# A change to a kernel

A Trainium2 kernel in raw Bass. Each change is traced through the code before it is run; then its result is given, and at the end why.

## The inputs

From the reference program:

~~~python
D_MODEL = 1024
BATCH = 1
SEQ = 512
DEPTH = 1
CTX_LEN = 256
GRID_W = 64
EXPAND = 2
D_INNER = EXPAND * D_MODEL
D_FOURIER = D_INNER // 4
FOURIER_GROUP = 64
N_FOURIER_GROUPS = D_FOURIER // FOURIER_GROUP
D_SSD = D_INNER - D_FOURIER
SSD_HEAD_DIM = 64
N_SSD_HEADS = D_SSD // SSD_HEAD_DIM
N_BC_GROUPS = 4
HEADS_PER_GROUP = N_SSD_HEADS // N_BC_GROUPS
D_STATE = 128
CONV_K = 3
CONV_CH = D_SSD + 2 * N_BC_GROUPS * D_STATE
CHUNK = 128
D_PROJ = 2 * D_FOURIER + D_SSD + CONV_CH + 2 * N_SSD_HEADS
PROJ_SPLITS = (D_FOURIER, 2 * D_FOURIER, 2 * D_FOURIER + D_SSD, 2 * D_FOURIER + D_SSD + CONV_CH)
EPS = 1e-6
DEPTH_2 = 2
HEAD_DIM = 64
HG_HEADS = 4
HG_WIDTH = HG_HEADS * HEAD_DIM
HG_CHUNK = 64
ATT_HEADS = 8
ATT_KV_HEADS = 2
ATT_WIDTH = ATT_HEADS * HEAD_DIM
ATT_KV_WIDTH = ATT_KV_HEADS * HEAD_DIM
WINDOW = 128
ROPE_THETA = 10000.0
SG_GROUPS = 4
SG_WIDTH = SG_GROUPS * HEAD_DIM
SG_CHUNK = 128
MIX_WIDTH = HG_WIDTH + ATT_WIDTH + SG_WIDTH
D_FF = 2816
N_NORMS = 8
def setup_inputs(seed=0):
    out = dict(first_inputs(seed))
    for name, value in second_inputs(seed + 1).items():
        if name != "x":
            out[name + "_2"] = value
    return out
def setup_inputs(seed=0):
    import zlib
    import numpy as np
    out = dict(_drawn_inputs(seed))
    spreads = {}
    factors = {'ctx': 8.0,
     'c_ctx': 8.0,
     'conv_b': 4.689,
     'd_skip': 4.04,
     'ssd_norm_w': 2.971,
     'b_fourier': 24.215,
     'attn_sinks_2': 8.0,
     'sg_ln_gain_2': 3.16,
     'hgrn_norm_gain_2': 3.584}
    for name, (base, spread) in spreads.items():
        noise = np.random.default_rng([zlib.crc32(name.encode()), seed]).standard_normal(out[name].shape)
        drawn = base * np.exp(spread * noise) if base else spread * noise
        out[name] = __import__('jax').numpy.asarray(drawn.astype(out[name].dtype))
    for name, factor in factors.items():
        out[name] = (out[name] * factor).astype(out[name].dtype)
    return out
~~~

## The kernel

This version passes the check below. Parts that the changes do not touch are left out, as marked.

~~~python
from contextlib import ExitStack
import numpy as np
import concourse.bass as bass
from concourse import mybir
F32 = mybir.dt.float32
F32R = mybir.dt.float32r
I32 = mybir.dt.int32
U8 = mybir.dt.uint8
ALU = mybir.AluOpType
ACT = mybir.ActivationFunctionType
AX = mybir.AxisListType
P = 128
SEQ = 512
CTX = 256
HALF = SEQ // 2
D = 1024
KT = D // P
EPS = 1e-6
SLOTS = 3
ADA_SLOTS = 7
ADA_SPLIT = 4
TURNED = 7
# ... lines 23 to 26 left out
UNIT = 8
# ... lines 28 to 44 left out
ADA_T = 3 * KT
# ... lines 46 to 49 left out
DT0, B0, XS0, C0, U0, ZF0, IN1A_T = 0, 1, 5, 17, 21, 25, 29
# ... lines 51 to 62 left out
WHOLE_UNITS = ADA_T * KT // UNIT
ADA_UNITS = WHOLE_UNITS * 2 // 3
ADA_WHOLE = (3, 5, 7, 9, 11, 13)
ADA_SLOT = {0: 0, 1: 1, 2: 2, 4: 3, 6: 0, 8: 1, 10: 2, 12: 3, 14: 2, 15: 3}
# ... lines 67 to 76 left out
    bank, earlier, last, ring = [], [], {}, 0
# ... lines 78 to 103 left out
    def done(self, name, *keys, bank_of=None):
        s = self.sem(name)
        self.n[name] += 1
        for key in keys:
            assert (name, key) not in self.values, (name, key)
            self.values[name, key] = self.n[name]
        if bank_of is not None:
            self.freed[bank_of] = (name, self.n[name])
        return s, 1
    def after(self, name, key):
        if self.counted is None:
            return self.sem(name), 1
        return self.sem(name), self.counted[0][name, key]
# ... lines 117 to 122 left out
C_ID, C_ONE, C_BLK, C_ROT, C_TRI, C_BELOW = range(0, 6 * P, P)
# ... lines 124 to 161 left out
P1_NORM, P1_ADA, P1_CONV, P1_CB, P1_SSD, P1_BF = 0, 8, 32, 32 + 180, 32 + 180 + 20, 32 + 180 + 32
P1_FIN, P1_C, P1_D, P1_DTB = P1_BF + 4, P1_BF + 12, P1_BF + 28, P1_BF + 52
P1_COLS = P1_DTB + 2
def build(nc, a, out, counted, stages):
    first_block, first_tile, units = stream_plan(stages)
    acc_of, earlier = accumulators(stages)
    ctx = ExitStack()
    with ctx:
        ev = Events(nc, ctx, counted)
        done, after, bank_free = ev.done, ev.after, ev.bank_free
        base = -(-nc.sbuf_base // 32) * 32
        def at(name, offset, shape, dt=F32):
            return nc.alloc_sbuf_tensor_at(name, [P, *shape], dt, offset=base + offset)
        def loads(*names):
            return {n: ctx.enter_context(nc.semaphore(f"loaded_{n}")) for n in names}
        KB = 1024
# ... lines 178 to 184 left out
        CONST = 96 * KB
        DYN = CONST + 15 * KB
        table = at("table", CONST, [C_COLS])
        masks = at("masks", CONST + 5 * KB, [len(LEVELS) + 1, P], U8)
        below = at("below", CONST + 4128, [P], U8)
        dt_tok = at("dt_tok", CONST + 4256, [4, HEADS])
        ident2 = at("ident2", CONST + 4640, [64], F32R)
        pairs = at("pairs", CONST + 13 * KB + 1536, [64], F32R)
        masks_f = at("masks_f", DYN + 28 * KB, [len(LEVELS) + 1, P])
        par2 = at("par2", CONST + 6 * KB, [DEPTH, P2_COLS])
        lower = at("lower", CONST + 6 * KB + 640, [DEPTH, 2, 2])
        small = at("small", CONST + 6 * KB + 704, [80])
        cos_t = at("cos_t", CONST + 7 * KB, [SEQ])
        sin_t = at("sin_t", CONST + 9 * KB, [SEQ])
        inv_rms = at("inv_rms", CONST + 11 * KB, [SEQ])
        sq_sum = at("sq_sum", CONST + 13 * KB, [SEQ])
        tmp = [at(f"tmp{i}", DYN + 88 * KB + 2 * KB * i, [SEQ]) for i in range(3)]
        SM = DYN + 94 * KB
# ... lines 203 to 246 left out
        cum = at("cum", CONST + 7 * KB, [SEQ + CTX])
        dft_c = at("dft_c", CONST + 10 * KB, [2 * P])
        tot_diag = at("tot_diag", CONST + 11 * KB, [4, DT_ROWS])
# ... lines 250 to 267 left out
        bias_rows = at("bias_rows", CONST + 13 * KB, [DT_ROWS // 16, P], F32R)
        bias_pieces = at("bias_pieces", DYN + 86 * KB, [DT_ROWS // 16, P])
        states = at("states", CONST + 7 * KB, [2, GC])
        y_part = at("y_part", CONST + 10 * KB, [2, GC])
        mix_hi2 = at("mix_hi2", DYN, [MIX_T - KT, SEQ], F32R)
        mix_lo2 = at("mix_lo2", DYN + 16 * KB, [MIX_T - KT, SEQ], F32R)
        par1 = at("par1", SM, [P1_COLS])
        mod = at("mod", SM + 1216, [ADA_T, 2])
# ... lines 276 to 278 left out
        ctx_w_tok = at("ctx_w_tok", SM + 2240, [2, DT_ROWS])
        dt_small = at("dt_small", SM + 2624, [8])
        ada_raw = [at(f"ada_raw{i}", o, [UNIT, P]) for i, o in
                   enumerate((36 * KB, 40 * KB, 44 * KB, DYN + 72 * KB, DYN + 76 * KB, DYN + 36 * KB, DYN + 88 * KB))]
# ... lines 283 to 290 stand in the diff
        ctx_total = at("ctx_total", DYN + 27 * KB, [CTX])
        ple_raw = at("ple_raw", DYN + 16 * KB, [PLE_T, SEQ])
        ple_hi = at("ple_hi", DYN + 20 * KB, [PLE_T, SEQ], F32R)
        ple_lo = at("ple_lo", DYN + 24 * KB, [PLE_T, SEQ], F32R)
        diagonal = [at(f"diagonal{i}", DYN + 92 * KB + KB * i, [2, P]) for i in range(2)]
        ident = table[:, C_ID:C_ID + P]
        ones = table[:, C_ONE:C_ONE + P]
        blk64 = table[:, C_BLK:C_BLK + P]
        rot = table[:, C_ROT:C_ROT + P]
        banks = ctx.enter_context(nc.psum_tensor("banks", [P, 8, SEQ], F32))
        bank = [banks[:, i] for i in range(8)]
        acc = bank
        norm_bank = bank[4]
        mix_bank = bank[5:]
        rot_bank = [bank[i] for i in (2, 7, 4, 7, 6)]
# ... lines 306 to 312 stand in the diff
        unit_split = ctx.enter_context(nc.semaphore("unit_split"))
        ld = loads("par1", "ctx", "dft_c", "dft_t", "x_again", "table", "masks", "par2", "pos", "h", *[f"mix{i}" for i in range(DEPTH)],
                   *[f"ple{i}" for i in range(DEPTH)])
        stored = ctx.enter_context(nc.semaphore("stored"))
        block = ctx.enter_context(nc.Block())
        def ada_loaded(u):
            return ada_landed[u % ADA_SLOTS], 16 * (u // ADA_SLOTS + 1)
        def unit_loaded(u):
            return raw_loaded[u % SLOTS], 16 * ((u - WHOLE_UNITS) // SLOTS + 1)
        split_units = units - WHOLE_UNITS
# ... lines 323 to 327 left out
        def _(sp):
            for u in range(WHOLE_UNITS):
                if u in (12, 16):
# ... lines 331 to 337 stand in the diff
                    sp.wait_ge(unit_split, r * SLOTS + (i + 1 - SLOTS))
                    sp.dma_start(raw[:, i], a["stream"][r * SLOTS + (WHOLE_UNITS + i)]).then_inc(raw_loaded[i], 16)
            for k in range(0, KT, 2):
                sp.wait_ge(*after("h_new", ("last", k + 1)))
                sp.dma_start(out[:, k:k + 2], h[:, k:k + 2]).then_inc(stored, 16)
            sp.wait_ge(stored, 16 * (KT // 2))
        @block.gpsimd
        def _(pool):
            unit_high = ev.sem("unit_high")
            split = [WHOLE_UNITS]
# ... lines 348 to 351 left out
            def low_parts(upto):
                while split[0] < upto:
                    u = split[0]
                    pool.wait_ge(unit_high, u + 1 - WHOLE_UNITS)
                    low_part(u % SLOTS).then_inc(unit_split, 1)
                    split[0] += 1
            def own_terms(g):
                pool.wait_ge(*after("cb_diag", ("x_own", g)))
                pool.tensor_tensor(y_tok[g][:, :, :].rearrange("p i (h f) -> p i h f", f=64),
                                   x_tok[:, :, g * GC:(g + 1) * GC].rearrange("p i (h f) -> p i h f", f=64),
                                   dt_tok[:, :, 6 * g:6 * g + 6].unsqueeze(3).broadcast_to([P, 4, 6, 64]), ALU.mult)\
# ... lines 363 to 375 left out
            for v in range(-6, HEADS):
                g, j = divmod(v + 6, 6)
                if g < GROUPS:
# ... lines 379 to 382 left out
                    elif j <= 4:
# ... lines 384 to 388 left out
            def low_rounds(upto):
                low_parts(min(upto, split[0] + (WHOLE_UNITS - split[0]) % SLOTS))
                begin, end = (split[0] - WHOLE_UNITS) // SLOTS, (upto - WHOLE_UNITS) // SLOTS
                if begin < end:
# ... lines 393 to 396 left out
                    split[0] = WHOLE_UNITS + end * SLOTS
                low_parts(upto)
            low_parts(WHOLE_UNITS + SLOTS * -(-(units_at("out1", 0) + 1 - WHOLE_UNITS) // SLOTS))
# ... lines 400 to 406 left out
        def units_to(q):
            layer, n = q
            return first_block[(("gu", layer, 0), ("in2", layer), ("gu", layer, 1), ("gate", layer))[n]] // UNIT
        @block.scalar
        def _(act):
            cast, last_copy = [WHOLE_UNITS], []
            def high_parts(upto):
                while cast[0] < min(upto, units):
                    u = cast[0]
                    act.wait_ge(*unit_loaded(u))
                    if u >= WHOLE_UNITS + SLOTS:
                        act.wait_ge(*after("product", ("unit", u - SLOTS)))
                    act.activation(whi[:, u % SLOTS], raw[:, u % SLOTS], ACT.Copy)\
                        .then_inc(*done("unit_high", ("unit", u)))
                    cast[0] += 1
            def tile_ready(stage, m, k):
                used = (first_block[stage] + (m + 1) * k) // UNIT
                high_parts(used + SLOTS - 1)
                act.wait_ge(*after("product", (stage, m)))
# ... lines 426 to 437 left out
            def inverse_halves(key):
                for e in range(2):
                    dst = inv_rms[:, e * HALF:e * HALF + HALF]
                    act.wait_ge(*after("summed", (key, e)))
                    act.activation(dst, bank[4 + e][:, 0:HALF], ACT.Ln, scale=1.0 / D, bias=eps).then_inc(*done("log", (key, e)))
# ... lines 443 to 466 left out
            def inverse_root(*sums):
                for key, n, src, dst in sums:
                    act.wait_ge(*after("summed", key))
# ... lines 470 to 523 left out
            def attention_masks(layer):
                act.activation(ident_r[:], ident, ACT.Copy)
                act.activation(mask_r[:], table[:, C_AMASK:C_AMASK + 2 * P], ACT.Copy, scale=1.0 / SCALE)\
                    .then_inc(*done("att_exp", (layer, "mask")))
            def attention(layer):
# ... lines 529 to 550 left out
                for i in range(16 + 2):
# ... lines 552 to 558 left out
                    elif i in (2, 3):
                        gating_high(layer, i - 2)
                    elif i in (7, 10):
# ... lines 562 to 580 left out
            def first_block_act():
                act.dma_start(par1[:, :], a["par1"]).then_inc(ld["par1"], 16)
                act.dma_start(h[:, :, :], a["x"].rearrange("p (k t) -> p k t", t=SEQ)).then_inc(ld["h"], 16)
# ... lines 584 to 590 stand in the diff
                log_and_exp()
                def ada_high(u):
                    act.wait_ge(*ada_loaded(u))
                    if u in ADA_BEFORE:
                        act.wait_ge(*after("product", ("unit", ADA_BEFORE[u])))
# ... lines 596 to 607 stand in the diff
                        act.wait_ge(*after("start_step", ("x_normed", k // 4)))
                    act.activation(x_scaled[:, k], x_scaled[:, k], ACT.Identity, bias=mod[:, k, 0:1], scale=in_scale[:, k, 0:1])\
                        .then_inc(*done("in_high", ("x_in", k)))
# ... lines 611 to 624 left out
                inverse_root(("x", D, norm_bank[:], norm_bank[:]))
                ada_high(6)
                inverse_root(("ctx", D, mix_bank[0][:, 0:CTX], mix_bank[0][:, 0:CTX]))
                ada_high(8)
                rows_out(0)
                ada_high(10)
                rows_out(1)
                rows_out(2)
                high_parts(WHOLE_UNITS + 1)
# ... lines 634 to 639 left out
                rows_out(3)
                modulated(2)
                modulated(3)
                high_parts(WHOLE_UNITS + 2)
# ... lines 644 to 654 stand in the diff
                    tile_ready("in1a", m, KT)
                    t = first_tile["in1a"] + m
                    if m == DT0:
                        act.activation(dt_raw[:, 0:SEQ], acc[acc_of[t]][:], ACT.Identity, bias=par1[:, P1_DTB:P1_DTB + 1])\
                            .then_inc(*done("dt_raw", 0, bank_of=t))
                        act.activation(dt_raw[:, SEQ:], ctx_bank[0][:, 0:CTX], ACT.Identity,
                                       bias=par1[:, P1_DTB:P1_DTB + 1]).then_inc(*done("dt_raw", 1))
                    elif U0 <= m < ZF0:
                        act.activation(u_in[:, m - U0], acc[acc_of[t]][:], ACT.Copy).then_inc(*done("u", m - U0, bank_of=t))
                    elif m >= ZF0:
                        act.activation(zf[:, m - ZF0], acc[acc_of[t]][:], ACT.Silu).then_inc(*done("zf", m - ZF0, bank_of=t))
                    if B0 + 1 <= m <= U0:
                        conv_out(m - 1)
                    if B0 + 2 <= m:
                        conv_tokens(m - 2)
                    if m == U0:
                        act.wait_ge(*after("conv_out", C0 + 3))
                        act.dma_start(dft_t[:, :, :], a["dft_t"].rearrange("p (i t) -> p i t", t=SEQ)).then_inc(ld["dft_t"], 16)
                    if m == U0 + 1:
# ... lines 674 to 690 left out
                for n in range(2 * GROUPS):
                    g, d = divmod(n, 2)
# ... lines 693 to 697 left out
                for v in range(-6, HEADS):
                    g, j = divmod(v + 6, 6)
# ... lines 700 to 713 left out
                    if g < GROUPS and j % 2:
                        m = 3 * g + j // 2
                        t = first_tile["in1b"] + m
                        act.wait_ge(*after("product", ("in1b", m)))
# ... lines 718 to 720 left out
                    if v == 0:
                        act.wait_ge(*after("dt_step", ("dt_rows", 0)))
                        act.dma_start(pos[:].bitcast(I32), a["positions"].broadcast_to([P, SEQ])).then_inc(ld["pos"], 16)
# ... lines 724 to 737 left out
                    if v >= 0 and v % 6 == 0:
                        act.wait_ge(*after("zs", v // 2 + 2))
                        act.activation(zs[:, v // 2:v // 2 + 3], zs[:, v // 2:v // 2 + 3], ACT.Silu).then_inc(*done("zs_silu", v // 6))
# ... lines 741 to 752 left out
                for m in range(KT):
                    if m < OUT1_LEADS:
                        high_parts(first_block["out1"] // UNIT + OUT1_LEADS * MIX_T // UNIT + SLOTS - 1)
                        act.wait_ge(*after("product", ("out1", m)))
# ... lines 757 to 764 left out
            def conv_out(m):
# ... lines 766 to 768 left out
                if m >= C0:
                    act.activation(c_x[:, n], buf[:, 0:SEQ], ACT.Silu, bias=b).then_inc(*done("conv_out", m))
                elif m < XS0:
                    act.activation(b_x[:, n], buf[:, 0:SEQ], ACT.Silu, bias=b)
                    act.activation(buf[:, SEQ:], buf[:, SEQ:], ACT.Silu, bias=b).then_inc(*done("conv_out", m))
                else:
                    act.activation(buf[:, :], buf[:, :], ACT.Silu, bias=b).then_inc(*done("conv_out", m))
            def conv_tokens(m):
# ... lines 777 to 785 left out
                act.activation(dst, mix_bank[2][:, 0:CTX].rearrange("p (i f) -> p i f", f=P), ACT.Copy)\
                    .then_inc(*done("conv_tok", m))
# ... lines 788 to 808 left out
            def mix1_high_part(t):
                act.wait_ge(*after("mix1", t))
                if t == 0:
                    act.wait_ge(*after("product", ("in1b", ST - 1)))
# ... lines 813 to 856 left out
            for layer in range(DEPTH):
                for s in range(4):
# ... lines 859 to 866 left out
                    if s in (0, 2):
                        gu = ("gu", layer, s // 2)
                        for j in range(FT):
                            tile_ready(gu, 2 * j + 1, KT)
                            act.wait_ge(*after("gate_scaled", (q, j)))
                            act.activation(tmp[0][:], tmp[0][:], ACT.Silu).then_inc(*done("silu", (q, j)))
# ... lines 873 to 911 left out
                            tile_ready(("gate", layer), m, KT)
# ... lines 913 to 928 left out
        def _(v):
# ... lines 930 to 1017 left out
            def hgrn_level(layer, n):
# ... lines 1019 to 1025 left out
                d, qs, ks = halves(diff[:, :, :]), halves(z[:, 0:2]), halves(key_k[:, :, :])
# ... lines 1027 to 1084 left out
            def attention(layer):
# ... lines 1086 to 1099 left out
                def probabilities(i):
# ... lines 1101 to 1106 left out
                    v.tensor_tensor(diagonal[i % 2][:, :, :], ident.unsqueeze(1).broadcast_to([P, 2, P]),
                                    st[:, 6].unsqueeze(2).broadcast_to([P, 2, P]), ALU.mult).then_inc(*done("att_scaled", (layer, i)))
# ... lines 1109 to 1138 left out
            def gating_out(layer):
                for g in range(2):
                    v.wait_ge(*after("sg_pe", ("sg_mixed", (layer, g))))
                    bias = mixpar[:, M2_SGB + g * P:M2_SGB + (g + 1) * P].unsqueeze(1).broadcast_to([P, 4, P])
# ... lines 1143 to 1148 left out
            def prepare():
# ... lines 1150 to 1166 left out
                v.tensor_tensor(small[:, 8:12].rearrange("p (l g) -> p l g", l=2), small[:, 8:12].rearrange("p (l g) -> p l g", l=2),
                                small[:, 6:8].unsqueeze(1).broadcast_to([P, 2, 2]), ALU.mult).then_inc(*done("prepared", "probs"))
# ... lines 1169 to 1213 left out
            def first_block_dve():
                v.wait_ge(*after("c_silu", "high"))
                v.tensor_tensor(c_parts[:, :, 2:4], c_silu[:, :, :], c_parts[:, :, 0:2].bitcast(F32), ALU.subtract)\
                    .then_inc(*done("start_step", ("c_low", 0)))
                def ada_low(u):
                    v.wait_ge(*after("ada_high", u))
                    if u in ADA_BEFORE:
                        v.wait_ge(*after("product", ("unit", ADA_BEFORE[u])))
                    v.tensor_tensor(ada_lo[:, ADA_SLOT[u]], ada_raw[u % ADA_SLOTS][:, :, :], ada_hi[:, ADA_SLOT[u]].bitcast(F32),
                                    ALU.subtract).then_inc(*done("ada_low", u))
# ... lines 1224 to 1226 left out
                def normed(key, dst, src, inverse):
                    n, t = src.shape[1:]
                    v.tensor_tensor(dst, src, inverse.unsqueeze(1).broadcast_to([P, n, t]), ALU.mult)\
                        .then_inc(*done("start_step", ("x_normed", key)))
                def modulation_half(e):
                    new, scales, k = slice(0, 12) if e == 0 else slice(12, 16), slice(8 + 4 * e, 12 + 4 * e), slice(4 * e, 4 * e + 4)
                    n = new.stop - new.start
                    v.wait_ge(*after("mod_turned", e))
                    v.tensor_tensor(mod[:, new], bank[TURNED][:, 2 * new.start:2 * new.stop].rearrange("p (m c) -> p m c", c=2),
                                    par1[:, P1_ADA + new.start:P1_ADA + new.stop].unsqueeze(2).broadcast_to([P, n, 2]), ALU.add)\
                        .then_inc(*done("start_step", ("mod", e)))
                    v.wait_ge(*after("start_step", ("mod", e)))
                    v.scalar_tensor_tensor(in_scale[:, k], mod[:, scales], 1.0,
# ... lines 1240 to 1245 stand in the diff
                def in_low(k):
                    for c, (src, hi, lo) in enumerate(((x_scaled, xhi, xlo), (ctx_scaled, ctx_hi, ctx_lo))):
                        v.wait_ge(*after("in_high", (k, c)))
                        v.tensor_tensor(lo[:, k], src[:, k], hi[:, k].bitcast(F32), ALU.subtract).then_inc(*done("in_low", (k, c)))
                ada_low(0)
                ada_low(1)
                for e in range(2):
                    squares_added(("x", e), x_total[e][:], x_sq[:, 4 * e:4 * e + 4])
                ada_low(2)
                squares_added("ctx", ctx_total[:], ctx_sq[:, :, :])
                v.wait_ge(ld["table"], 16)
                v.tensor_tensor(join[0:4], ident[0:4, 0:2], ident[0:4, 2:4], ALU.add).then_inc(*done("start_step", ("c_low", "join")))
                ada_low(4)
                ada_low(6)
                v.wait_ge(*after("inverse", "x"))
                normed(0, x_scaled[:, 0:4], h[:, 0:4], norm_bank[:])
                ada_low(8)
                ada_low(10)
# ... lines 1264 to 1268 left out
                ada_low(12)
                ada_low(14)
                ctx_modulated(0)
                ada_low(15)
# ... lines 1273 to 1278 left out
                for k in range(4, KT):
                    in_low(k - 2)
                    ctx_modulated(k)
                in_low(KT - 2)
# ... lines 1283 to 1297 stand in the diff
                wave_form(2)
                wave_low(0)
                wave_low(1)
                wave_form(3)
# ... lines 1302 to 1304 left out
                for n in range(2 * GROUPS):
                    g, d = divmod(n, 2)
                    if n >= 2:
                        v.wait_ge(*after("state", n - 2))
                    v.tensor_tensor(ctx_weighted[n % 2][:, :, :].rearrange("p i (h f) -> p i h f", f=64),
                                    ctx_tok[:, :, g * GC:(g + 1) * GC].rearrange("p i (h f) -> p i h f", f=64),
                                    ctx_w_tok[:, :, d * HEADS + 6 * g:d * HEADS + 6 * g + 6].unsqueeze(3)
                                    .broadcast_to([P, 2, 6, 64]), ALU.mult).then_inc(*done("ctx_weighted", n))
                for m in range(FT4):
                    t = first_tile["four"] + m
                    v.wait_ge(*after("product", ("four", m)))
                    v.scalar_tensor_tensor(zf[:, m], acc[acc_of[t]][:], par1[:, P1_BF + m:P1_BF + m + 1], zf[:, m],
# ... lines 1317 to 1321 left out
                for s in range(-6, HEADS):
                    g, j = divmod(s + 6, 6)
# ... lines 1324 to 1349 left out
                for m in range(KT):
                    t = first_tile["out1"] + m
                    v.wait_ge(*after("product", ("out1", m)))
                    v.scalar_tensor_tensor(h[:, m], acc[acc_of[t]][:], mod[:, 2 * KT + m, 0:1], h[:, m], ALU.mult, ALU.add)\
# ... lines 1354 to 1359 left out
            def convolve(m):
                t = first_tile["in1a"] + m
                w = par1[:, P1_CONV + 9 * (m - B0):P1_CONV + 9 * (m - B0) + 9]
                buf = conv[m % 2]
                v.wait_ge(*after("product", ("in1a", m)))
                if m >= B0 + 2:
                    v.wait_ge(*after("conv_out" if m - 2 >= C0 else "conv_turned", m - 2))
# ... lines 1367 to 1370 left out
                for tap in (0, 1, 2, 3, 5, 6, 7, 8):
# ... lines 1372 to 1375 left out
                    v.scalar_tensor_tensor(dst[:, ys, xs_], src[:, yi, xi], w[:, tap:tap + 1], dst[:, ys, xs_],
                                           ALU.mult, ALU.add)\
                        .then_inc(*(done("conv", m, bank_of=t) if tap == 8 and m >= C0 else
                                    done("conv_tap", (m, tap), bank_of=t if tap == 8 else None)))
                    last = tap
                if m < C0:
# ... lines 1382 to 1451 left out
            def own_scale(g):
# ... lines 1453 to 1455 left out
                v.tensor_tensor(cbd, cbt[g % 2][:, :, :],
                                ident.unsqueeze(1).broadcast_to([P, 4, P]), ALU.mult).then_inc(*done("cb_diag", (g, 0)))
# ... lines 1458 to 1524 left out
            for layer in range(DEPTH):
                for s in range(4):
# ... lines 1527 to 1535 left out
                    if s in (0, 2):
                        gu = ("gu", layer, s // 2)
                        for j in range(FT):
                            t = first_tile[gu] + 2 * j
                            v.wait_ge(*after("product", (gu, 2 * j)))
                            v.tensor_tensor(tmp[0][:], acc[acc_of[t]][:], inv_rms[:], ALU.mult)\
                                .then_inc(*done("gate_scaled", (q, j), bank_of=t))
                            v.wait_ge(*after("product", (gu, 2 * j + 1)))
# ... lines 1544 to 1554 left out
                    elif s == 1:
                        def projected(m):
                            t = first_tile["in2", layer] + m
                            v.wait_ge(*after("product", (("in2", layer), m)))
# ... lines 1559 to 1585 left out
                    else:
                        for m in range(KT):
                            t = first_tile["gate", layer] + m
                            v.wait_ge(*after("product", (("gate", layer), m)))
# ... lines 1590 to 1597 left out
                        for m in range(KT):
                            t = first_tile["proj", layer] + m
                            v.wait_ge(*after("product", (("proj", layer), m)))
# ... lines 1601 to 1613 left out
        def _(pe):
            def product(stage, tiles, k_tiles, hi, lo, source, key, after_first=None, leading=False, after_tile=None):
# ... lines 1616 to 1618 left out
                for ms, k in order:
                    x_h, x_l = (hi[:, k], lo[:, k]) if hi is not None else (mix1_hi(k), mix1_lo(k))
                    if leading and k == 0 and ms[0] == 0:
                        for e in range(2):
                            s = slice(e * HALF, e * HALF + HALF)
                            for m in ms:
                                t = first_tile[stage] + m
                                if e == 0 and earlier[t] is not None:
                                    pe.wait_ge(*(bank_free(earlier[t]) or (ev.sem("product"), 1)))
                                u, i = place(stage, m, k, k_tiles, leads)
                                if e == 0:
                                    pe.wait_ge(unit_split, u + 1 - WHOLE_UNITS)
# ... lines 1631 to 1636 left out
                    for m in ms if not (leading and k == 0 and ms[0] == 0) else []:
                        t = first_tile[stage] + m
                        if k == 0 and earlier[t] is not None:
                            pe.wait_ge(*(bank_free(earlier[t]) or (ev.sem("product"), 1)))
                        u, i = place(stage, m, k, k_tiles, leads)
                        if i == 0 or k == 0:
                            pe.wait_ge(unit_split, u + 1 - WHOLE_UNITS)
# ... lines 1644 to 1650 left out
                    for m in ms:
# ... lines 1652 to 1660 left out
                        if keys:
                            mm.then_inc(*done("product", *keys))
# ... lines 1663 to 1668 left out
            def sum_features(key, last, dst=None, srcs=None, lhs=None):
# ... lines 1670 to 1674 left out
                mm.then_inc(*done("summed", key))
            def sum_squares(key, name, q):
                if name == "h_sq":
                    pe.wait_ge(*after("sq_added", (name, q, KT - 1)))
                    pe.matmul(norm_bank[:], ones, sq_sum[:], start=True, stop=True).then_inc(*done("summed", key))
                else:
# ... lines 1681 to 1689 left out
                    for e, s in enumerate(halves):
                        pe.wait_ge(*after(name, (q, KT - 1, e)))
                        pe.matmul(bank[4 + e][:, 0:HALF], ones, tmp[1 + (KT - 1) % 2][:, s], start=False, stop=True)\
                            .then_inc(*done("summed", (key, e)))
# ... lines 1694 to 1697 left out
            def hgrn_scores(layer, n):
# ... lines 1699 to 1704 left out
                qs, ks = (z[:, 0:2], key_k[:, :, :]) if n == 0 else (q_dec[:, :, :], k_dec[:, :, :])
# ... lines 1706 to 1761 left out
            def attention(layer):
                def score(i):
# ... lines 1764 to 1768 left out
                    elif i == 0:
# ... lines 1770 to 1782 left out
                def turn_probs(i):
# ... lines 1784 to 1786 left out
                    elif i == 1:
# ... lines 1788 to 1796 left out
                def values(i):
                    t, n = divmod(i, 4)
# ... lines 1799 to 1801 left out
                    elif n == 0 and t == 1:
# ... lines 1803 to 1824 left out
            def gating_step(layer, m):
                if m == 12:
                    pe.wait_ge(*after("sg_act", ("gelu", layer)))
                    for g in range(2):
                        mm = pe.matmul(acc[2][:], ones, z[:, 10 + g], start=(g == 0), stop=(g == 1))
                    mm.then_inc(*done("sg_pe", ("ln_mean", layer)))
                elif m == 13:
                    sum_features((layer, "ln"), after("sg_act", ("ln_sq", layer)), acc[3][:], [ln_sq[:, 0], ln_sq[:, 1]])
                elif m == 15:
# ... lines 1834 to 1837 left out
                elif m == 16:
# ... lines 1839 to 1847 left out
            def first_block_pe():
                pe.wait_ge(*after("start_step", ("c_low", 0)))
                def modulation(u):
                    n, k = divmod(2 * u, KT)
                    if u in ADA_SLOT:
                        pe.wait_ge(*after("ada_low", u))
                        for part in (ada_hi, ada_lo):
                            for i in range(2):
                                mm = pe.matmul(mod_bank[n][0:4, :], c_parts[:, k + i], part[:, ADA_SLOT[u], 4 * i:4 * i + 4],
                                               start=(k == 0 and i == 0 and part is ada_hi),
                                               stop=(k == KT - 2 and i == 1 and part is ada_lo), skip_group_check=True)
                    else:
                        pe.wait_ge(*ada_loaded(u))
                        for i in range(2):
# ... lines 1862 to 1890 stand in the diff
                pe.wait_ge(*after("x_added", ("x", 0)))
                sum_features("x", after("x_added", ("x", 1)), norm_bank[:], [total[:] for total in x_total])
                modulation(4)
                sum_features("ctx", after("x_added", "ctx"), mix_bank[0][:, 0:CTX], [ctx_total[:]])
                for u in range(5, 12):
                    modulation(u)
                    if u in (9, 11):
                        turn_rows(0 if u == 9 else 1)
                turn_rows(2)
                for u in range(12, ADA_UNITS):
                    modulation(u)
                in_leads(lambda: turn_rows(3))
# ... lines 1903 to 1913 stand in the diff
                    wave_tokens(j)
                    if j >= 2:
                        wave(j - 2)
# ... lines 1917 to 1921 left out
                product("four", FT4, FT4, four_hi, four_lo, "four", lambda k: k,
# ... lines 1923 to 1926 left out
            def rest_of_out():
                for m in range(OUT1_LEADS, KT):
# ... lines 1929 to 1931 left out
                    for k in range(MIX_T):
                        u, i = place("out1", m, k, MIX_T, OUT1_LEADS)
                        if i == 0:
                            pe.wait_ge(unit_split, u + 1 - WHOLE_UNITS)
# ... lines 1936 to 1939 left out
                        keys = [("unit", u)] * (i == UNIT - 1) + [("out1", m)] * (k == MIX_T - 1)
                        if keys:
                            mm.then_inc(*done("product", *keys))
# ... lines 1943 to 1951 left out
            def in_leads(turn_last):
                for k in range(KT):
                    for m in range(IN1A_LEADS):
                        u, i = place("in1a", m, k, KT, IN1A_LEADS)
                        dst, cdst = acc[acc_of[first_tile["in1a"] + m]][:], ctx_bank[m][:, 0:CTX]
                        if i == 0:
                            pe.wait_ge(unit_split, u + 1 - WHOLE_UNITS)
# ... lines 1959 to 1968 left out
                        keys = [("unit", u)] * (i == UNIT - 1) + [("in1a", m)] * last
                        if keys:
                            mm.then_inc(*done("product", *keys))
                    if k == 0:
                        turn_last()
            def in_tile(stage, m, with_ctx):
                t, u = first_tile[stage] + m, first_block[stage] // UNIT + m
                dst, cdst = acc[acc_of[t]][:], ctx_bank[m % 2][:, 0:CTX]
                if counted and earlier[t] >= ADA_T:
# ... lines 1978 to 1980 left out
                pe.wait_ge(unit_split, u + 1 - WHOLE_UNITS)
# ... lines 1982 to 1988 left out
                        pe.matmul(cdst, w_h, ctx_lo[:, k], start=False, stop=False)
                        pe.matmul(cdst, w_l, ctx_hi[:, k], start=False, stop=last)
                    mm = pe.matmul(dst, w_l, xhi[:, k], start=False, stop=last)
# ... lines 1992 to 1998 stand in the diff
                    mm = pe.transpose(mix_bank[2][:, i * P:(i + 1) * P], buf[:, SEQ + i * P:SEQ + (i + 1) * P], ident)
                mm.then_inc(*done("conv_turned", m))
# ... lines 2001 to 2006 stand in the diff
                    pe.wait_ge(*after("wave_act", ("wave_tok_out", j - 1)))
                for i in range(4):
                    mm = pe.matmul(bank[6 + i // 2][:, i % 2 * 2 * P:(i % 2 + 1) * 2 * P], u_in[:, j, i * P:(i + 1) * P], dft_c[:, :],
                                   start=True, stop=True)
                mm.then_inc(*done("four", ("wave_tok", j)))
            def wave(j):
                if j == 0:
                    pe.wait_ge(ld["dft_t"], 16)
                    pe.wait_ge(*after("conv", C0 - 1))
                elif j == 2:
# ... lines 2017 to 2022 left out
            def turn_steps():
                pe.wait_ge(*after("dt_step", ("dt_weight", 0)))
                pe.wait_ge(*after("zf", 1))
                for i in range(6):
                    pe.transpose(bank[1][:, i * 64:(i + 1) * 64], dt[2][0:64, i * P:(i + 1) * P], ident[0:64, 0:64])
                pe.wait_ge(*after("dt_act", "decay"))
                for n, src in enumerate((dt_raw, dt[1])):
                    for i in range(4):
                        c = (4 * n + i) * 64
                        mm = pe.transpose(bank[2][:, c:c + 64], src[0:64, i * P:(i + 1) * P], ident[0:64, 0:64])
                mm.then_inc(*done("dt_turned", 0))
            def ssd():
                def zs_half(m, half, between=None):
                    t, u = first_tile["in1b"] + m, units_at("in1b", m)
                    if half == 0:
                        if counted:
                            pe.wait_ge(*bank_free(earlier[t]))
                        pe.wait_ge(unit_split, u + 1 - WHOLE_UNITS)
# ... lines 2041 to 2047 left out
                    if half:
                        mm.then_inc(*done("product", ("unit", u), ("in1b", m)))
                def rows(hd):
# ... lines 2051 to 2058 left out
                    for d, b in enumerate((4 + hd % 2, 6)):
                        r = d * HEADS + hd
                        one_row = ident2[:, r:r + 1].broadcast_to([P, P])
                        pe.matmul(bank[b], one_row, cum_rows[:], start=True, stop=False)
                        c = r % 16 * 4
                        mm = pe.matmul(bank[b].rearrange("p (i f) -> p i f", f=P), bias_rows[:, r // 16],
                                       pairs[:, c:c + 4].unsqueeze(2).broadcast_to([P, 4, P]), start=False, stop=True)
                    mm.then_inc(*done("ssd_rows", hd))
                def cb(g):
# ... lines 2068 to 2075 left out
                    if g == 0:
                        pe.wait_ge(*after("dt_step", ("tot_diag", 0)))
                        pe.matmul(bank[3][:, 0:4 * DT_ROWS], ones[0:64], tot_diag[0:64].rearrange("p i r -> p (i r)"),
                                  start=True, stop=True).then_inc(*done("cb", ("decay_rows", 0)))
                def y_off(g, c):
                    if c:
                        pe.wait_ge(*after("states", (g, c)))
                    else:
# ... lines 2084 to 2086 left out
                        elif g >= 3:
# ... lines 2088 to 2118 left out
                def out_part(ks):
                    for k in ks:
                        for m in range(OUT1_LEADS):
# ... lines 2122 to 2125 left out
                            if m == 0:
                                if i == 0:
                                    pe.wait_ge(unit_split, u + 1 - WHOLE_UNITS)
# ... lines 2129 to 2134 left out
                            if keys:
                                mm.then_inc(*done("product", *keys))
# ... lines 2137 to 2177 left out
                        product(("gate", layer), KT, KT, xhi, xlo, "x", tile, pre_sum, True)
# ... lines 2179 to 2222 left out
def lay_out_first(i, into):
# ... lines 2224 to 2227 left out
    ada = blocks_of(i["w_ada"][0]).reshape(ADA_T // 4, 4, KT, P, P).transpose(0, 2, 1, 3, 4).reshape(-1, P, P)
# ... lines 2229 to 2274 left out
~~~

## The check

Each version is built for the chip and then run in the instruction-level simulator with its race detector on. The run must end, and the outputs must be finite and agree with the reference within bounds. A version can fail by a data race, a semaphore race, a deadlock, NaN or inf, wrong values, a read of memory that it has not written, or a refusal by the build. The simulator fills memory that was never written with NaN and refuses most reads of bytes that still belong to an earlier tile. The race detector takes semaphore waits and drains, with what follows from them, as order. Queue order serves between TensorE's matmuls and transposes, except in the row-tile case below; on another engine it does not order a compute instruction's write after an earlier compute instruction's read, whatever the distance. It also counts as data races, when nothing orders them, two engines on one PSUM bank and 32-partition quadrant, reads included; two matmuls from different row tiles of one tiling mode into one bank and quadrant; and two Pool instructions in which different Q7 cores both read or both write the same 16 partitions, the cores being counted from each operand's start partition. A wait on an engine's compute instruction covers its earlier compute instructions. Most reads of SBUF or PSUM bytes last written under another tensor's name are refused, padding included.

## Change 1, to the kernel above

~~~diff
--- before.py
+++ after.py
@@ -283,8 +283,8 @@
         ada_hi = at("ada_hi", 48 * KB, [ADA_SPLIT, UNIT, P], F32R)
         ada_lo = at("ada_lo", 64 * KB, [ADA_SPLIT, UNIT, P], F32R)
         mod_rows = at("mod_rows", DYN + 40 * KB, [D * 2])
-        gate_rows = at("gate_rows", DYN + 32 * KB, [D])
-        c_silu = at("c_silu", DYN + 24 * KB, [KT, 2])
+        gate_sum = at("gate_sum", CONST + 11 * KB, [2, SEQ])
+        c_silu = par1[:, P1_C:P1_C + 2 * KT].rearrange("p (k c) -> p k c", c=2)
         c_parts = at("c_parts", DYN + 24 * KB + 64, [KT, 4], F32R)
         join = at("join", DYN + 24 * KB + 192, [2])
         x_total = [inv_rms, sq_sum]
@@ -306,7 +306,7 @@
         turn_bank = [norm_bank, mix_bank[2]]
         inv_post = banks[:, 4:6, 0:HALF]
         y_normed = banks[:, 4:6, HALF:SEQ]
-        mod_bank = [bank[i] for i in (0, 1, 2, 3, 6, 7)]
+        mod_bank = [bank[i] for i in range(4)]
         ctx_bank = [norm_bank, mix_bank[0]]
         raw_loaded = [ctx.enter_context(nc.semaphore(f"raw_loaded{i}")) for i in range(SLOTS)]
         ada_landed = [ctx.enter_context(nc.semaphore(f"ada_loaded{i}")) for i in range(ADA_SLOTS)]
@@ -331,7 +331,8 @@
                     for i in ((0,) if u == 12 else (1, 2)):
                         sp.dma_start(raw[:, i], a["stream"][WHOLE_UNITS + i]).then_inc(raw_loaded[i], 16)
                 if u >= ADA_SLOTS:
-                    sp.wait_ge(*(after("ada_low", u - ADA_SLOTS) if u - ADA_SLOTS in ADA_SLOT else after("product", ("unit", u - ADA_SLOTS))))
+                    sp.wait_ge(*(after("ada_low", u - ADA_SLOTS) if u - ADA_SLOTS in ADA_SLOT else
+                                 after("product", ("unit", u - ADA_SLOTS)) if u - ADA_SLOTS < ADA_UNITS else after("gate_added", (u - ADA_SLOTS, 1))))
                 sp.dma_start(ada_raw[u % ADA_SLOTS][:, :, :], a["stream"][u]).then_inc(ada_landed[u % ADA_SLOTS], 16)
             with sp.Fori(1, split_units // SLOTS) as r:
                 for i in range(SLOTS):
@@ -584,7 +585,7 @@
                 act.dma_start(ctx_raw[:, :, :], a["ctx"].rearrange("p (k t) -> p k t", t=CTX)).then_inc(ld["ctx"], 16)
                 act.dma_start(table[:, :], a["table"]).then_inc(ld["table"], 16)
                 act.wait_ge(ld["par1"], 16)
-                act.activation(c_silu[:, :, :], par1[:, P1_C:P1_C + 2 * KT].rearrange("p (k c) -> p k c", c=2), ACT.Silu)\
+                act.activation(c_silu, c_silu, ACT.Silu)\
                     .then_inc(*done("c_silu", 0))
                 act.wait_ge(*after("c_silu", 0))
                 act.activation(c_parts[:, :, 0:2], c_silu[:, :, :], ACT.Copy).then_inc(*done("c_silu", "high"))
@@ -596,12 +597,7 @@
                     act.activation(ada_hi[:, ADA_SLOT[u]], ada_raw[u % ADA_SLOTS][:, :, :], ACT.Copy).then_inc(*done("ada_high", u))
                 def rows_out(n):
                     act.wait_ge(*after("product", ("ada", n)))
-                    if n < 4:
-                        act.activation(mod_rows[0:4, n * SEQ:(n + 1) * SEQ], mod_bank[n][0:4, :], ACT.Copy)\
-                            .then_inc(*done("mod_rows", n))
-                    else:
-                        act.activation(gate_rows[0:2, (n - 4) * SEQ:(n - 3) * SEQ], mod_bank[n][0:2, :], ACT.Copy)\
-                            .then_inc(*done("mod_rows", n))
+                    act.activation(mod_rows[0:4, n * SEQ:(n + 1) * SEQ], mod_bank[n][0:4, :], ACT.Copy).then_inc(*done("mod_rows", n))
                 def modulated(k):
                     if k in (0, 4):
                         act.wait_ge(*after("start_step", ("in_scale", k // 4)))
@@ -644,11 +640,8 @@
                 for k in range(4, KT):
                     modulated(k)
                 high_parts(WHOLE_UNITS + SLOTS)
-                rows_out(4)
                 for m in range(IN1A_T):
-                    if m == 2:
-                        rows_out(5)
-                    elif m == 6:
+                    if m == 6:
                         lower_bounds()
                     if m >= ZF0:
                         wave_tokens(m - ZF0)
@@ -1240,6 +1233,18 @@
                                            par1[:, P1_NORM + 4 * e:P1_NORM + 4 * e + 4].unsqueeze(2).broadcast_to([P, 4, 2]),
                                            ALU.add, ALU.mult).then_inc(*done("start_step", ("in_scale", e)))
                     v.wait_ge(*after("start_step", ("in_scale", e)))
+                def gate_terms(u):
+                    n, pair = divmod(u - ADA_UNITS, KT // 2)
+                    v.wait_ge(*ada_loaded(u))
+                    for i in range(2):
+                        k = 2 * pair + i
+                        w = ada_raw[u % ADA_SLOTS][:, 4 * i:4 * i + 4].rearrange("p j f -> p (j f)")
+                        if k == 0:
+                            v.tensor_scalar(gate_sum[:, n], w, c_silu[:, k, 0:1], None, ALU.mult).then_inc(*done("gate_added", (u, i)))
+                        else:
+                            v.wait_ge(*after("gate_added", (u, i - 1) if i else (u - 1, 1)))
+                            v.scalar_tensor_tensor(gate_sum[:, n], w, c_silu[:, k, 0:1], gate_sum[:, n], ALU.mult, ALU.add)\
+                                .then_inc(*done("gate_added", (u, i)))
                 def ctx_modulated(k):
                     v.tensor_scalar(ctx_scaled[:, k], ctx_scaled[:, k], in_scale[:, k, 1:2], mod[:, k, 1:2], ALU.mult, ALU.add)\
                         .then_inc(*done("in_scaled", (k, 1)))
@@ -1283,15 +1288,17 @@
                 in_low(KT - 1)
                 v.wait_ge(ld["masks"], 16)
                 v.tensor_copy(masks[:, :, :], masks_f[:, :, :]).then_inc(*done("masks", 0))
+                v.wait_ge(*after("summed", "x"))
+                for u in range(ADA_UNITS, WHOLE_UNITS):
+                    gate_terms(u)
                 for m in range(B0, U0):
                     if m == B0 + 5:
                         prepare()
-                    if m == B0 + 2:
-                        v.wait_ge(*after("mod_turned", "gate"))
-                        v.tensor_tensor(mod[:, 2 * KT:], bank[6][:, 0:2 * KT].rearrange("p (m c) -> p m c", c=2),
-                                        par1[:, P1_ADA + 2 * KT:P1_ADA + ADA_T].unsqueeze(2).broadcast_to([P, KT, 2]), ALU.add)\
-                            .then_inc(*done("start_step", ("mod", "gate")))
                     convolve(m)
+                v.wait_ge(*after("mod_turned", "gate"))
+                v.tensor_tensor(mod[:, 2 * KT:], bank[6][:, 0:2 * KT].rearrange("p (m c) -> p m c", c=2),
+                                par1[:, P1_ADA + 2 * KT:P1_ADA + ADA_T].unsqueeze(2).broadcast_to([P, KT, 2]), ALU.add)\
+                    .then_inc(*done("start_step", ("mod", "gate")))
                 step_sizes()
                 wave_form(0)
                 wave_form(1)
@@ -1862,29 +1869,22 @@
                             mm = pe.matmul(mod_bank[n][0:2, :], c_silu[:, k + i], ada_raw[u % ADA_SLOTS][:, 4 * i:4 * i + 4],
                                            start=False, stop=(k == KT - 2 and i == 1), skip_group_check=True)
                     mm.then_inc(*done("product", ("unit", u), *([("ada", n)] if k == KT - 2 else [])))
-                def gate_rows_part(n, ks):
-                    for k in ks:
-                        u = (n * KT + k) // 2
-                        if k % 2 == 0:
-                            pe.wait_ge(*ada_loaded(u))
-                        mm = pe.matmul(mod_bank[n][0:2, :], c_silu[:, k], ada_raw[u % ADA_SLOTS][:, k % 2 * 4:k % 2 * 4 + 4],
-                                       start=(k == 0), stop=(k == KT - 1))
-                        if k % 2:
-                            mm.then_inc(*done("product", ("unit", u), *([("ada", n)] if k == KT - 1 else [])))
+                def gate_columns():
+                    pe.wait_ge(*after("gate_added", (WHOLE_UNITS - 1, 1)))
+                    pe.wait_ge(*after("conv_tok", C0 - 1))
+                    for m in range(KT):
+                        mm = pe.matmul(bank[6][:, 2 * m:2 * m + 2], gate_sum[:, m // 4, m % 4 * P:m % 4 * P + P], ones[:, 0:2],
+                                       start=True, stop=True)
+                    mm.then_inc(*done("mod_turned", "gate"))
                 def turn_rows(n):
                     pe.wait_ge(*after("mod_rows", n))
                     if n == 0:
                         pe.wait_ge(*after("start_step", ("c_low", "join")))
                     for m in range(4 * n, 4 * n + 4):
-                        if n < 4:
-                            mm = pe.matmul(bank[TURNED][:, 2 * m:2 * m + 2], mod_rows[0:4, m * P:(m + 1) * P], join[0:4],
-                                           start=True, stop=True)
-                        else:
-                            c = m - 2 * KT
-                            mm = pe.matmul(bank[6][:, 2 * c:2 * c + 2], gate_rows[0:2, c * P:(c + 1) * P], ident[0:2, 0:2],
-                                           start=True, stop=True)
-                    if n in (2, 3, 5):
-                        mm.then_inc(*done("mod_turned", {2: 0, 3: 1, 5: "gate"}[n]))
+                        mm = pe.matmul(bank[TURNED][:, 2 * m:2 * m + 2], mod_rows[0:4, m * P:(m + 1) * P], join[0:4],
+                                       start=True, stop=True)
+                    if n in (2, 3):
+                        mm.then_inc(*done("mod_turned", n - 2))
                 for u in range(4):
                     modulation(u)
                 pe.wait_ge(ld["table"], 16)
@@ -1903,11 +1903,8 @@
                 for m in range(ZF0):
                     if m >= IN1A_LEADS:
                         in_tile("in1a", m, m < C0)
-                    if m < 2:
-                        gate_rows_part(4 + m, range(KT))
-                    elif m == 2:
-                        turn_rows(4)
-                        turn_rows(5)
+                    if m == U0 + 1:
+                        gate_columns()
                     if B0 <= m - 2 < C0:
                         turn_conv(m - 2)
                 for j in range(FT4):
@@ -1992,7 +1989,7 @@
                 mm.then_inc(*done("product", ("unit", u), (stage, m)))
             def turn_conv(m):
                 pe.wait_ge(*after("conv_out", m))
-                pe.wait_ge(*(after("conv_tok", m - 1) if m > B0 else after("start_step", ("mod", "gate"))))
+                pe.wait_ge(*(after("conv_tok", m - 1) if m > B0 else after("start_step", ("mod", 1))))
                 buf = conv[m % 2]
                 turn(mix_bank[1], buf if m >= XS0 else b_x[:, m - B0])
                 for i in range(2):
@@ -2001,6 +1998,7 @@
             def wave_tokens(j):
                 if j == 0:
                     pe.wait_ge(ld["dft_c"], 16)
+                    pe.wait_ge(*after("start_step", ("mod", "gate")))
                     pe.wait_ge(*after("conv_tok", C0 - 1))
                     pe.wait_ge(*after("u", FT4 - 1))
                 else:
~~~

### Trace

1. The diff, in order.
 - `gate_rows` goes. `gate_sum` comes at CONST+11 KB, [2, 512] F32. `c_silu` becomes a view of `par1` columns 256..271.
 - `mod_bank` shrinks to banks 0..3.
 - SP's slot-release wait for units from 16 on moves to `gate_added`.
 - ACT does the Silu in place. `rows_out(4)` and `rows_out(5)` are dropped.
 - DVE gains `gate_terms` for units 16..23. The gate read of bank 6 moves after all `convolve` calls.
 - PE loses `gate_rows_part` and `turn_rows(4)`/`(5)`, and gains `gate_columns` at m == 22.
 - `turn_conv(B0)` waits on `("mod", 1)`. `wave_tokens(0)` waits on `("mod", "gate")`.

2. `c_silu`. P1_BF = 244, P1_FIN = 248, P1_C = 256, P1_D = 272, so 2*KT = 16 columns fit exactly. `par1` is created before the view, and P1_COLS = 298 is 1192 bytes, below `mod` at SM+1216. ACT waits for `ld["par1"]`, writes in place, and waits for `("c_silu", 0)` before the Copy. In `first_block_dve` DVE starts with a wait on `("c_silu", "high")`. PE starts with one on `("c_low", 0)`, which follows it. Every reader of the new values is ordered, and each byte carries the name `par1`.

3. `gate_sum` bytes. It spans CONST+11..15 KB, exactly `inv_rms` (11..13) and `sq_sum` (13..15), which serve as `x_total`. The last printed reader of those sums is the PE `sum_features("x", ...)`. DVE waits `after("summed", "x")` before the first term. `dft_c` ends at CONST+11 KB, so it stays clear. `tot_diag` (11 KB), `bias_rows` (13 KB) and `pairs` (13 KB+1536) overlap it. `step_sizes()` comes after DVE's wait on `("mod_turned", "gate")`, so anything written there follows the PE read. The lines that write `pairs` are left out, and so is its order against `gate_columns`.

4. `gate_terms` by hand. ADA_T = 24, WHOLE_UNITS = 24, ADA_UNITS = 16.
 - u = 16: n = 0, pair = 0. k = 0 uses `tensor_scalar` and writes; k = 1 waits for `(16, 0)` and adds.
 - u = 17: k = 2 waits for `(16, 1)`.
 - u = 20: n = 1, k = 0 is a fresh write, so the unwritten second half is never read.
 - u = 23: k = 6 waits for `(22, 1)`, then k = 7 for `(23, 0)`.
 
 The same-engine read-after-write, which the Trainium skill's Vector engine page calls stale without a semaphore, is waited for each time. All keys are distinct. The scalar is a [P, 1] F32 and the stream is [P, 512] in SBUF, which are legal operands.

5. Values. The host layout gives group, k, four blocks, so slots 4i..4i+3 hold 512 output columns for k = 2*pair+i. Each partition accumulates its share over k. `gate_columns` then uses lhsT = `gate_sum[:, m // 4, m % 4 * P ...]` and rhs = `ones[:, 0:2]`, which sums over the partitions and gives [128, 2] per m. Is a table of ones really 1? The norm code applies 1/D separately through `scale=1.0 / D`, so yes. Both output columns now hold the index-0 vector, where column 1 used to be the context vector. The printed consumer reads `mod[:, 2 * KT + m, 0:1]` only, so the difference is not seen there.

6. SP and slots. Units 16..23 take slots 2, 3, 4, 5, 6, 0, 1, 2. Loads 17..22 release on units 10..15 through `ada_low` or `product`. Load 23 waits for `gate_added (16, 1)`, the last DVE read of slot 2. Could that block the stream? The wait holds SP before the `Fori`, so units from 27 on are delayed. DVE reaches unit 16 after `in_low(KT - 1)`, `masks` and `summed x`. These need ACT's modulated parts and PE's first steps; ACT's `high_parts(WHOLE_UNITS + SLOTS)` needs only units 24..26, loaded at u = 12 and 16. There is no cycle. Slot 2's count for u = 23 is 16*(3+1) = 64, with loads 2, 9, 16, 23 before it: it matches.

7. Later reuse of the `ada_raw` regions, now read by DVE instead of PE. The old PE reads at m = 0 and 1 came after `("in1a", 1)`, assuming that two lead tiles were used, so `convolve(B0)`'s buffer could not lie there. Later conv writes follow the wait chain through `conv_tap` events, which come after the gate reads on DVE. ACT's `conv_out` outputs, `u_in` and `zf` follow conversions that wait on DVE. `dt_raw` is written at m == 0, before any such wait; formerly `rows_out(4)` preceded it, covering slots 2..5. The address of `dt_raw` is left out, so no overlap is shown.

8. PSUM banks 6 and 7. `turn_conv(B0)` writes bank 6 and bank 7. Bank 7 held the turned rows; the DVE read for e = 1 signals `("mod", 1)`, and e = 0 is earlier on DVE. Bank 6 has no gate rows yet. The new wait is sufficient.

9. `gate_columns` at m = 22. The last `turn_conv` is 16, at m = 18. PE waits for `conv_tok (16)`, the ACT read of banks 6 and 7, and for `gate_added (23, 1)`. ACT reaches `conv_tokens(16)` at m = 18 after `conv_out(17)`, which needs DVE's convolution of tile 17, whose product is long issued. ACT's cast target there is below unit 45 and needs product of unit 41, also issued. No circular wait. Each of eight matmuls has `start=True` on separate columns of bank 6; the flag clears bits, not data, so earlier columns survive.

10. DVE gate read. After `convolve(20)` DVE waits for `("mod_turned", "gate")`. PE needs in_tile 21 and 22 first; those need accumulator banks freed by convolutions or ACT copies already ahead, and nothing of `step_sizes`. `wave_tokens(0)`, which overwrites bank 6, waits for the DVE read. PE posts `mod_turned` with keys 0, 1 and "gate" in program order, and DVE alone posts `start_step` in the printed lines, so counts remain monotone.

11. Removed waits. Banks 0..3 are still released by `mod_rows` 0..3. With `gate_rows` and `mod_bank` entries 4 and 5 gone, the printed code indexes neither. `turn_rows` is called with n up to 3, so `mod_turned` keys 0 and 1 come from n - 2.

12. Weighing. Printed lines show no certain fault. The riskiest new access is `gate_sum` over `inv_rms`/`sq_sum` with a lifetime up to m = 22; its start is closed by `v.wait_ge(*after("summed", "x"))` and its end by the DVE wait on `("mod_turned", "gate")`. The remaining doubt is a data race with an unseen writer such as `pairs` or `dt_raw`. The forecast is a pass.

Verdict before the run: it passes the check (chance of passing: 73 in 100).

### Result

The version passed the check.

## Why change 1 passed

A near version failed with a data race:

~~~text
PsumBankConflict: PSUM bank conflict (core 0): PE WRITE(banks) and the earlier DVE READ(banks) both use PSUM bank 6, partitions 0-31, and nothing orders them: the earlier instruction is DVE instruction #310 and engine PE is only synchronized with DVE instructions through #309.
Prior Instruction I-4536 : DVE TensorTensor wait:S[mod_turned]>=3 out=[dt.float32@mod_160_set+32:[[48, 128], [1, 16]]] in=[dt.float32@banks_set+3072:[[4096, 128], [1, 16]], dt.float32@par1_159_set+24:[[298, 128], [1, 8], [0, 2]]] op=AluOpType.add  update:S[start_step]++1
[cut]
~~~

From that version to this one:

~~~diff
--- before.py
+++ after.py
@@ -1999,4 +1999,5 @@
                 if j == 0:
                     pe.wait_ge(ld["dft_c"], 16)
+                    pe.wait_ge(*after("start_step", ("mod", "gate")))
                     pe.wait_ge(*after("conv_tok", C0 - 1))
                     pe.wait_ge(*after("u", FT4 - 1))
~~~

The weakest place is bank 6. The gate columns are now produced late: PE writes them in `gate_columns()` at `m == U0 + 1`, and DVE reads them into `mod[:, 2 * KT:]` only after the last `convolve`. `wave_tokens(0)` then writes `bank[6 + i // 2]`, which is bank 6 for i = 0 and 1.

In the kernel before the change, `turn_conv(B0)` waited on `("mod", "gate")`, long before any wave. That wait now names `("mod", 1)`. The remaining waits of `wave_tokens(0)`, on `dft_c`, `("conv_tok", C0 - 1)` and `("u", FT4 - 1)`, concern a load and ACT's work; none follows from the DVE gate read. The added `pe.wait_ge(*after("start_step", ("mod", "gate")))` does.

The near version lacks exactly that line. Its message names a DVE TensorTensor waiting for `mod_turned` at 3, the third count after keys 0 and 1, which reads `banks_set+3072` (bank 6) and writes `mod`. PE is synchronized only through DVE #309, while the read is #310. The PE write is cut from the message; it is likely the first `wave_tokens(0)` matmul. The deciding rule comes from the check and the message: two engines on one bank and quadrant, reads included, need an order. The Trainium skill's PSUM page states the same hazard for the chip.

The trace in hindsight. The forecast was right. Step 10 decided it: it places the DVE read after `convolve(20)` and closes the bank 6 reuse with the wait in `wave_tokens(0)`. Step 8 correctly clears the earlier use by `turn_conv(B0)`. Step 12 names `gate_sum` as the riskiest access, though the near run shows that the bank 6 read needed the new line.

Step 7 rested on left-out lines: the number of lead tiles was assumed and the address of `dt_raw` is not printed. Step 3 left the order of the `pairs` writer open. The pass settles both doubts for the simulator's race detector; a chip run is not run.

To carry over. When a read of a PSUM bank is moved later in a kernel, check that each later writer of that bank is ordered after the read, above all where an earlier wait that used to cover it is retargeted.
